# A change to a kernel

A Trainium2 kernel in Tile. Each change is traced through the code before it is run; then its result is given, and at the end why.

## The inputs

From the reference program:

~~~python
D_MODEL = 2048
BATCH = 1
SEQ = 256
DEPTH = 1
HEAD_DIM = 128
N_HEADS_DSA = 8
N_HEADS_MOBA = 8
KV_LATENT = 256
IDX_HEADS = 16
IDX_DIM = 64
DSA_TOPK_MAX = 256
MOBA_BLOCK = 256
MOBA_TOPK_MAX = 3
N_MEM = 256
N_HEADS_MEM = 4
D_FF = -(-8 * D_MODEL // (3 * 256)) * 256
ATTN_Q_BLOCK = 128
MOBA_Q_BLOCK = 64
DSA_WIDTH = N_HEADS_DSA * HEAD_DIM
MOBA_WIDTH = N_HEADS_MOBA * HEAD_DIM
MEM_WIDTH = N_HEADS_MEM * HEAD_DIM
SPLIT_SIZES = (DSA_WIDTH, KV_LATENT, IDX_HEADS * IDX_DIM, IDX_DIM, IDX_HEADS,
               MOBA_WIDTH, MOBA_WIDTH, MOBA_WIDTH, D_MODEL, D_MODEL)
IN_WIDTH = sum(SPLIT_SIZES)
ALPHA = (2.0 * DEPTH) ** 0.25
BETA = (8.0 * DEPTH) ** -0.25
LN_EPS = 1e-5
kernel_name = 'hybrid_dsa_moba_gated_deepnorm'
_drawn_inputs = setup_inputs
def setup_inputs(seed: int = 0) -> dict:
    key = jax.random.key(seed)
    ks = jax.random.split(key, 20)
    f32 = jnp.float32
    def nrm(k, shape, scale):
        return jax.random.normal(k, shape, f32) * scale
    v_off = sum(SPLIT_SIZES[:7])
    col_scale = jnp.ones((IN_WIDTH,), f32).at[v_off:v_off + MOBA_WIDTH].set(BETA)
    kv_scale = jnp.ones((2 * MEM_WIDTH,), f32).at[MEM_WIDTH:].set(BETA)
    return {
        'x': nrm(ks[0], (BATCH, SEQ, D_MODEL), 1.0),
        'mem': nrm(ks[1], (BATCH, N_MEM, D_MODEL), 1.0),
        'w_in': nrm(ks[2], (DEPTH, D_MODEL, IN_WIDTH), D_MODEL ** -0.5) * col_scale,
        'b_gate': nrm(ks[3], (DEPTH, 2, D_MODEL), 0.02),
        'kv_norm_g': 1.0 + nrm(ks[4], (DEPTH, KV_LATENT), 0.02),
        'idx_k_norm_g': 1.0 + nrm(ks[5], (DEPTH, IDX_DIM), 0.02),
        'idx_k_norm_b': nrm(ks[6], (DEPTH, IDX_DIM), 0.02),
        'w_uk': nrm(ks[7], (DEPTH, N_HEADS_DSA, HEAD_DIM, KV_LATENT), HEAD_DIM ** -0.5),
        'w_uv': nrm(ks[8], (DEPTH, N_HEADS_DSA, KV_LATENT, HEAD_DIM), BETA * KV_LATENT ** -0.5),
        'w_o_dsa': nrm(ks[9], (DEPTH, DSA_WIDTH, D_MODEL), BETA * DSA_WIDTH ** -0.5),
        'w_o_moba': nrm(ks[10], (DEPTH, MOBA_WIDTH, D_MODEL), BETA * MOBA_WIDTH ** -0.5),
        'w_out': nrm(ks[11], (DEPTH, D_MODEL, D_MODEL), BETA * D_MODEL ** -0.5),
        'w_q_mem': nrm(ks[12], (DEPTH, D_MODEL, MEM_WIDTH), D_MODEL ** -0.5),
        'w_kv_mem': nrm(ks[13], (DEPTH, D_MODEL, 2 * MEM_WIDTH), D_MODEL ** -0.5) * kv_scale,
        'w_o_mem': nrm(ks[14], (DEPTH, MEM_WIDTH, D_MODEL), BETA * MEM_WIDTH ** -0.5),
        'w_ffn_in': nrm(ks[15], (DEPTH, D_MODEL, 2 * D_FF), BETA * D_MODEL ** -0.5),
        'w_ffn_out': nrm(ks[16], (DEPTH, D_FF, D_MODEL), BETA * D_FF ** -0.5),
        'ln_g': 1.0 + nrm(ks[17], (DEPTH, 3, D_MODEL), 0.02),
        'ln_b': nrm(ks[18], (DEPTH, 3, D_MODEL), 0.02),
    }
def setup_inputs(seed=0):
    import zlib
    import numpy as np
    out = dict(_drawn_inputs(seed))
    spreads = {}
    factors = {'b_gate': 8.0, 'kv_norm_g': 8.0, 'idx_k_norm_g': 8.0, 'idx_k_norm_b': 8.0}
    for name, (base, spread) in spreads.items():
        noise = np.random.default_rng([zlib.crc32(name.encode()), seed]).standard_normal(out[name].shape)
        drawn = base * np.exp(spread * noise) if base else spread * noise
        out[name] = __import__('jax').numpy.asarray(drawn.astype(out[name].dtype))
    for name, factor in factors.items():
        out[name] = (out[name] * factor).astype(out[name].dtype)
    return out
~~~

## The kernel

This version passes the check below.

~~~python
from contextlib import ExitStack
import numpy as np
import concourse.bass as bass
import concourse.tile as tile
from concourse import mybir
from concourse._compat import with_exitstack
from concourse.masks import make_identity
F32 = mybir.dt.float32
F32R = mybir.dt.float32r
AF = mybir.ActivationFunctionType
ALU = mybir.AluOpType
AX = mybir.AxisListType
P = 128
S = 256
NT = S // P
D = 2048
ND = D // P
HD = 128
NH = 8
LAT = 256
IH = 16
IDIM = 64
TOPK = min(256, S // 4)
NMH = 4
DFF = 5632
C_QD, C_KV, C_QI = 0, 1024, 1280
C_KI, C_QM, C_KM, C_VM = 2304, 2384, 3408, 4432
C_GA, C_GB = 5456, 7504
ALPHA = float(2.0 ** 0.25)
EPS = 1e-5
SCALE = float(HD ** -0.5)
BIG = 1e30
TAKEN = -3e38
KC = 2
NTURN = 2
W = 512
class Side:
    def __init__(self):
        self.queue = []
    def add(self, gen):
        self.queue.append(gen)
    def step(self, n=1):
        while n > 0 and self.queue:
            try:
                next(self.queue[0])
                n -= 1
            except StopIteration:
                self.queue.pop(0)
    def finish(self):
        while self.queue:
            self.step(1)
@with_exitstack
def trunk(ctx: ExitStack, tc: tile.TileContext, a, out: bass.AP):
    nc = tc.nc
    const = ctx.enter_context(tc.tile_pool(name="const", bufs=1))
    big = ctx.enter_context(tc.tile_pool(name="big", bufs=14))
    stream = ctx.enter_context(tc.tile_pool(name="stream", bufs=3))
    work = ctx.enter_context(tc.tile_pool(name="work", bufs=2))
    acc = ctx.enter_context(tc.tile_pool(name="acc", bufs=4, space=bass.MemoryType.PSUM))
    aux = ctx.enter_context(tc.tile_pool(name="aux", bufs=4, space=bass.MemoryType.PSUM))
    dram = ctx.enter_context(tc.tile_pool(name="dram", bufs=6, space=bass.MemoryType.DRAM))
    side = Side()
    last = [None]
    later = []
    def flush():
        for g in list(later):
            try:
                next(g)
            except StopIteration:
                later.remove(g)
    count = [0]
    def nm(s):
        count[0] += 1
        return f"{s}_{count[0]}"
    def b8(dtype=F32R):
        return big.tile([P, D], dtype, tag="b8", name=nm("b8"))
    def ps_aux(dtype=F32):
        return aux.tile([P, W], dtype, tag="aux", name=nm("aux"))
    def ps_acc():
        return acc.tile([P, W], F32, tag="acc", name=nm("acc"))
    def stage(dtype=F32):
        return work.tile([P, W], dtype, tag="stage", name=nm("stage"), bufs=4)
    def f(ap):
        return ap.bitcast(F32)
    class Quad:
        def __init__(self, k=4, t=256):
            self.t = b8()
            self.mixed = False
            self.hi = self.t[:, :1024].rearrange("p (k t) -> p k t", k=k)
            self.lo = self.t[:, 1024:].rearrange("p (k t) -> p k t", k=k)
    def split(hi, lo, src, eng=None):
        nc.scalar.activation(hi, src, AF.Copy)
        (eng or nc.vector).tensor_tensor(lo, src, f(hi), op=ALU.subtract)
    ident = const.tile([P, P], F32, name="ident")
    make_identity(nc, ident)
    identr = const.tile([P, P], F32R, name="identr")
    nc.vector.tensor_copy(identr, ident)
    mhalf = const.tile([P, 1], F32, name="mhalf")
    nc.gpsimd.memset(mhalf, -0.5)
    dist, dsel = [], []
    for tt in range(NT):
        k = P * (tt + 1)
        di = const.tile([P, k], F32, name=f"dist{tt}")
        nc.gpsimd.iota(di, pattern=[[-1, k]], base=tt * P, channel_multiplier=1,
                       allow_small_or_imprecise_dtypes=True)
        nc.gpsimd.affine_select(out=di, in_=di, pattern=[[-1, k]], compare_op=ALU.is_ge, fill=BIG,
                                base=tt * P, channel_multiplier=1)
        dist.append(di)
        dsel.append(const.tile([P, k], F32, name=f"dsel{tt}"))
    def row_of(src, n, name):
        t = const.tile([P, n], F32, name=name)
        nc.sync.dma_start(t, src.partition_broadcast(P))
        return t
    def bias_chunk(src):
        t = work.tile([P, W], F32, tag="bias", name=nm("bias"), bufs=3)
        nc.sync.dma_start(t, src.partition_broadcast(P))
        return t
    def rstd(dst, var, scale):
        nc.gpsimd.tensor_scalar(dst, var, scale, EPS, op0=ALU.mult, op1=ALU.add)
        nc.gpsimd.tensor_tensor(dst, dst, mhalf, op=ALU.pow)
    def to_quad(q, tt, src):
        p = ps_aux()
        for i in range(4):
            nc.tensor.transpose(p[:, i * P:(i + 1) * P], src[:, i * P:(i + 1) * P], ident)
        sl = slice(tt * P, (tt + 1) * P)
        pv = p.rearrange("p (k t) -> p k t", k=4)
        split(q.hi[:, :, sl], q.lo[:, :, sl], pv)
    def later_quad(q, tt, src):
        to_quad(q, tt, src)
        yield
    def turn(q, src, mixed=True):
        q.mixed = mixed
        yield from turned(q.hi, q.lo, src, mixed)
    def turned(hi, lo, src, mixed):
        n = src.shape[0]
        t = work.tile([P, S // 32, P], F32, tag="turn", name=nm("turn"), bufs=NTURN)[:, :n // 32]
        for i in range(4):
            nc.sync.dma_start(t[32 * i:32 * i + 32], src[:, i * P:(i + 1) * P].rearrange("(t i) c -> i t c", i=32))
        yield
        tr = work.tile([P, 4, S], F32, tag="tr", name=nm("tr"))[:, :, :n]
        v = t.rearrange("p t (j k) -> p k t j", k=4) if mixed else t.rearrange("p t (k j) -> p k t j", k=4)
        for i in range(4):
            nc.vector.transpose(tr[:, i, :], v[:, i])
        nc.scalar.activation(hi, tr, AF.Copy)
        yield
        nc.vector.tensor_tensor(lo, tr, f(hi), op=ALU.subtract)
    def spill():
        return dram.tile([S, W], F32, tag="spill", name=nm("spill"))
    def keep(d, tt, src):
        nc.sync.dma_start(d[tt * P:(tt + 1) * P, :], src)
    def chunk_in(pieces, c, n, held=False, mixed=False, fine=None, eng=None):
        raw = stream.tile([P, KC, W], F32, tag="raw", name=nm("raw"), bufs=5)
        at = 0
        for w in pieces:
            m = w.shape[1]
            if mixed:
                g = c * KC // 4
                rows = w[g * W:(g + 1) * W, :].rearrange("(p k) n -> p k n", k=4)[:, c * KC % 4:c * KC % 4 + KC, :]
            else:
                rows = w[c * KC * P:(c + 1) * KC * P, :].rearrange("(k p) n -> p k n", p=P)
            for k in ([slice(i, i + 1) for i in range(KC)] if fine else [slice(0, KC)]):
                last[0] = nc.sync.dma_start(raw[:, k, at:at + m], rows[:, k, :])
                if fine:
                    next(fine, None)
            at += m
        t = b8() if held else stream.tile([P, D], F32R, tag="hl", name=nm("hl"), bufs=4)
        hi, lo = [t[:, i * KC * W:(i + 1) * KC * W].rearrange("p (k n) -> p k n", k=KC) for i in range(2)]
        for k in ([slice(i, i + 1) for i in range(KC)] if fine else [slice(0, KC)]):
            split(hi[:, k, :n], lo[:, k, :n], raw[:, k, :n], eng)
        return hi, lo
    def chunk_mm(o, act, tt, c, kts, n, w):
        hi, lo = w
        sl = slice(tt * P, (tt + 1) * P)
        for kk in range(KC):
            k = c * KC + kk
            q = act[k // 4]
            xh, xl = q.hi[:, k % 4, sl], q.lo[:, k % 4, sl]
            nc.tensor.matmul(o[:, :n], xh, hi[:, kk, :n], start=k == 0, stop=False)
            nc.tensor.matmul(o[:, :n], xh, lo[:, kk, :n], start=False, stop=False)
            nc.tensor.matmul(o[:, :n], xl, hi[:, kk, :n], start=False, stop=k == kts - 1)
    def product(act, pieces, steps=1, before=None, first=None, seq=0, stream_seq=0, done=None):
        n = sum(w.shape[1] for w in pieces)
        kts = pieces[0].shape[0] // P
        nchunk = kts // KC
        out = [ps_acc() for _ in range(NT)]
        for c in range(nchunk - seq):
            w = chunk_in(pieces, c, n, mixed=act[c * KC // 4].mixed, fine=first if c == 0 else None)
            if first is not None and c == 0:
                for _ in first:
                    pass
            if before is not None:
                before(c)
            for tt in range(NT):
                chunk_mm(out[tt], act, tt, c, kts, n, w)
            flush()
            side.step(steps)
        if seq:
            ws = []
            for i, c in enumerate(range(nchunk - seq, nchunk)):
                ws.append(chunk_in(pieces, c, n, held=i >= stream_seq, mixed=act[c * KC // 4].mixed, eng=nc.gpsimd if i % 4 == 2 else None))
                chunk_mm(out[0], act, 0, c, kts, n, ws[-1])
                side.step(steps)
            done(0, out[0])
            for i, c in enumerate(range(nchunk - seq, nchunk)):
                chunk_mm(out[1], act, 1, c, kts, n, ws[i])
                side.step(steps)
            done(1, out[1])
        elif done is not None:
            for tt in range(NT):
                done(tt, out[tt])
        return out
    def mm3(o, lh, ll, rh, rl, start, stop):
        nc.tensor.matmul(o, lh, rh, start=start, stop=False)
        nc.tensor.matmul(o, lh, rl, start=False, stop=False)
        nc.tensor.matmul(o, ll, rh, start=False, stop=stop)
    x, mem = a["x"][0], a["mem"][0]
    w_in = a["w_in"][0]
    xT = [Quad() for _ in range(4)]
    def load_x(c):
        if c % 2 and c < 6:
            j = (c + 1) // 2
            for _ in turn(xT[j], x[:, j * W:(j + 1) * W]):
                pass
    def first_x():
        raw = stream.tile([P, NT, W], F32, tag="raw", name=nm("raw"), bufs=5)
        for tt in range(NT):
            nc.sync.dma_start(raw[:, tt, :], x[tt * P:(tt + 1) * P, :W])
            yield
            to_quad(xT[0], tt, raw[:, tt, :])
    x0 = first_x()
    next(x0)
    ukT, uv = [], []
    def latent_weights():
        raw = b8(F32)
        rows = a["w_uk"][0].rearrange("h d c -> (h d) c")
        for i in range(4):
            nc.sync.dma_start(raw[32 * i:32 * i + 32].rearrange("p (t c) -> p t c", c=LAT // 4),
                              rows[:, i * LAT // 4:(i + 1) * LAT // 4].rearrange("(t i) c -> i t c", i=32))
        rawv = b8(F32)
        for cc in range(2):
            nc.sync.dma_start(rawv[:, cc * 1024:(cc + 1) * 1024].rearrange("p (h d) -> p h d", h=NH),
                              a["w_uv"][0].rearrange("h (c k) d -> k c h d", k=2)[cc])
        yield
        for cc in range(2):
            q = b8()
            tr = work.tile([P, 4, S], F32, tag="tr", name=nm("tr")).rearrange("p k t -> p (k t)")
            v = raw.rearrange("p (t j k) -> p k t j", k=2, j=32)[:, cc]
            for g in range(4):
                nc.vector.transpose(tr[:, g * S:(g + 1) * S], v[:, g * 8:(g + 1) * 8])
            split(q[:, :1024], q[:, 1024:], tr)
            ukT.append(q)
            yield
        for cc in range(2):
            q = b8()
            split(q[:, :1024], q[:, 1024:], rawv[:, cc * 1024:(cc + 1) * 1024])
            uv.append(q)
            yield
    qi = []
    for g in range(2):
        if g == 1:
            side.add(latent_weights())
        ps = product(xT, [w_in[:, C_QI + g * W:C_QI + (g + 1) * W]], before=load_x if g == 0 else None, first=x0 if g == 0 else None)
        t = b8().rearrange("p (h t) -> p h t", h=8)
        for tt in range(NT):
            sl = slice(tt * P, (tt + 1) * P)
            qs = work.tile([P, 8, 2, IDIM], F32R, tag="tr", name=nm("tr"))
            pv = ps[tt].rearrange("p (h d) -> p h d", h=8)
            split(qs[:, :, 0, :], qs[:, :, 1, :], pv)
            for i in range(2):
                p = ps_aux(F32R)
                for j in range(4):
                    nc.tensor.transpose(p[:, j * P:(j + 1) * P],
                                        qs[:, i * 4 + j, :, :].rearrange("p a b -> p (a b)"), identr)
                pt = f(p).rearrange("p (h t) -> p h t", h=4)
                nc.scalar.activation(t[:, i * 4:i * 4 + 4, sl], pt, AF.Copy)
        qi.append(t)
    kvg = row_of(a["kv_norm_g"][0], LAT, "kvg")
    kig = row_of(a["idx_k_norm_g"][0], IDIM, "kig")
    kib = row_of(a["idx_k_norm_b"][0], IDIM, "kib")
    widx = const.tile([P, NT, IH], F32, name="widx")
    ckv = [stage()[:, :LAT] for _ in range(NT)]
    ckT = const.tile([P, 2, 2, S], F32R, name="ckT")
    kiA = const.tile([P, S], F32R, name="kiA")
    kiB = const.tile([P, S], F32R, name="kiB")
    ps = product(xT, [w_in[:, C_KV:C_QI], w_in[:, C_KI:C_QM]])
    for tt in range(NT):
        sl = slice(tt * P, (tt + 1) * P)
        p = ps[tt]
        junk = stage()
        ssq = work.tile([P, 1], F32, tag="ssq", name=nm("ssq"))
        nc.scalar.activation(junk[:, :LAT], p[:, :LAT], AF.Square, accum_out=ssq)
        r = work.tile([P, 1], F32, tag="rst", name=nm("rst"))
        rstd(r, ssq, 1.0 / LAT)
        nc.vector.scalar_tensor_tensor(ckv[tt], p[:, :LAT], r, kvg, op0=ALU.mult, op1=ALU.mult)
        st = work.tile([P, 6], F32, tag="st1", name=nm("st1"))
        mv = work.tile([P, 2], F32, tag="mv1", name=nm("mv1"))
        nc.vector.bn_stats(st, p[:, LAT:LAT + IDIM])
        nc.vector.bn_aggr(mv, st)
        r2 = work.tile([P, 1], F32, tag="rst2", name=nm("rst2"))
        rstd(r2, mv[:, 1:2], 1.0)
        kn = work.tile([P, IDIM], F32, tag="kn", name=nm("kn"))
        nc.vector.tensor_scalar(kn, p[:, LAT:LAT + IDIM], mv[:, 0:1], r2, op0=ALU.subtract, op1=ALU.mult)
        nc.vector.tensor_tensor(kn, kn, kig, op=ALU.mult)
        nc.vector.tensor_tensor(kn, kn, kib, op=ALU.add)
        nc.scalar.activation(widx[:, tt, :], p[:, LAT + IDIM:LAT + IDIM + IH], AF.Copy, scale=float(IH ** -0.5))
        ks = work.tile([P, 2, 2, IDIM], F32R, tag="ks", name=nm("ks"), bufs=1)
        nc.vector.tensor_copy(ks[:, 0, 0, :], kn)
        nc.vector.tensor_tensor(ks[:, 0, 1, :], kn, f(ks[:, 0, 0, :]), op=ALU.subtract)
        nc.vector.tensor_copy(ks[:, 1, 1, :], f(ks[:, 0, 0, :]))
        nc.vector.tensor_copy(ks[:, 1, 0, :], f(ks[:, 0, 1, :]))
        pk = ps_aux(F32R)
        for i in range(2):
            nc.tensor.transpose(pk[:, i * P:(i + 1) * P], ks[:, i, :, :].rearrange("p a b -> p (a b)"), identr)
        nc.vector.tensor_copy(kiA[:, sl], f(pk[:, 0:P]))
        nc.vector.tensor_copy(kiB[:, sl], f(pk[:, P:2 * P]))
        pc = ps_aux()
        for cc in range(2):
            nc.tensor.transpose(pc[:, cc * P:(cc + 1) * P], ckv[tt].rearrange("p (c k) -> p k c", k=2)[:, cc], ident)
        split(ckT[:, 0, :, sl], ckT[:, 1, :, sl], pc[:, :2 * P].rearrange("p (c t) -> p c t", c=2))
    khT, vh = [], []
    def latent_heads():
        for g in range(2):
            q = Quad()
            for i in range(2):
                p = ps_aux()
                for j in range(2):
                    h = g * 4 + i * 2 + j
                    for cc in range(2):
                        w = ukT[cc]
                        mm3(p[:, j * S:(j + 1) * S], w[:, h * P:(h + 1) * P], w[:, 1024 + h * P:1024 + (h + 1) * P],
                            ckT[:, 0, cc, :], ckT[:, 1, cc, :], cc == 0, cc == 1)
                pv = p.rearrange("p (k t) -> p k t", k=2)
                split(q.hi[:, 2 * i:2 * i + 2, :], q.lo[:, 2 * i:2 * i + 2, :], pv)
                yield
            khT.append(q)
        for g in range(2):
            q = Quad(k=2)
            for kt in range(NT):
                sl = slice(kt * P, (kt + 1) * P)
                p = ps_aux()
                for cc in range(2):
                    w = uv[cc]
                    mm3(p, ckT[:, 0, cc, sl], ckT[:, 1, cc, sl], w[:, g * W:(g + 1) * W],
                        w[:, 1024 + g * W:1024 + (g + 1) * W], cc == 0, cc == 1)
                split(q.hi[:, kt, :], q.lo[:, kt, :], p)
                yield
            vh.append(q)
    side.add(latent_heads())
    def heads(act, col, wsrc, steps=1, near=False):
        ps = product(act, [wsrc[:, col:col + W]], steps)
        q = Quad()
        d = None if near else spill()
        for tt in range(NT):
            s = stage()
            if near:
                nc.scalar.activation(s, ps[tt], AF.Copy)
                later.append(later_quad(q, tt, s))
            else:
                nc.scalar.activation(s.rearrange("p (a h j) -> p a h j", a=4, h=4),
                                     ps[tt].rearrange("p (h a j) -> p a h j", a=4, h=4), AF.Copy)
                keep(d, tt, s)
        if not near:
            later.append(turn(q, d, False))
        return q
    def attention(q, kT, v, bias, slopes, oT, causal):
        width = 384 if causal else 512
        PT = [b8()[:, :4 * width].rearrange("p (h t) -> p h t", h=4) for _ in range(2)]
        ss = []
        for tt in range(NT):
            sl = slice(tt * P, (tt + 1) * P)
            nk = P * (tt + 1) if causal else S
            per = W // nk
            s = work.tile([P, 4, S], F32, tag="s", name=nm("s"))[:, :, :nk]
            mx = work.tile([P, 4], F32, tag="mx", name=nm("mx"), bufs=4)
            sm = work.tile([P, 4], F32, tag="sm", name=nm("sm"), bufs=4)
            ss.append((s, mx, sm, nk))
            for b in range(4 // per):
                p = ps_aux()
                for j in range(per):
                    h = b * per + j
                    mm3(p[:, j * nk:(j + 1) * nk], q.hi[:, h, sl], q.lo[:, h, sl],
                        kT.hi[:, h, :nk], kT.lo[:, h, :nk], True, True)
                if bias is not None:
                    for j in range(per):
                        h = b * per + j
                        nc.vector.scalar_tensor_tensor(s[:, h, :], bias[tt], -slopes[h] / SCALE,
                                                       p[:, j * nk:(j + 1) * nk], op0=ALU.mult, op1=ALU.add)
                else:
                    nc.scalar.activation(s[:, b * per:(b + 1) * per, :],
                                         p.rearrange("p (h k) -> p h k", h=per), AF.Copy)
                yield
        for s, mx, sm, nk in ss:
            nc.vector.tensor_reduce(mx, s, axis=AX.X, op=ALU.max)
            nc.gpsimd.tensor_scalar(mx, mx, -SCALE, None, op0=ALU.mult)
        yield
        for s, mx, sm, nk in ss:
            for h in range(4):
                nc.scalar.activation(s[:, h, :], s[:, h, :], AF.Exp, bias=mx[:, h:h + 1], scale=SCALE,
                                     accum_out=sm[:, h:h + 1])
            nc.vector.reciprocal(sm, sm)
            yield
            if not causal:
                for h in range(4):
                    nc.vector.tensor_scalar(s[:, h, :], s[:, h, :], sm[:, h:h + 1], None, op0=ALU.mult)
        if causal:
            ds = [spill() for _ in range(NT)]
            for tt, (s, mx, sm, nk) in enumerate(ss):
                for kt in range(nk // P):
                    st = stage()
                    for h in range(4):
                        nc.vector.tensor_scalar(st.rearrange("p (a h j) -> p h a j", a=4, h=4)[:, h],
                                                s[:, h, kt * P:(kt + 1) * P].rearrange("p (a j) -> p a j", a=4),
                                                sm[:, h:h + 1], None, op0=ALU.mult)
                    keep(ds[kt], tt, st)
                    yield
            yield
            yield
            for kt in range(NT):
                sl = slice(kt * S, kt * S + S - kt * P)
                yield from turned(PT[0][:, :, sl], PT[1][:, :, sl], ds[kt][kt * P:], False)
                yield
        else:
            yield
            yield
        for tt, (s, mx, sm, nk) in enumerate([] if causal else ss):
            nkt = nk // P
            for b in range(nkt):
                p = ps_aux()
                hs = 4 // nkt
                for j in range(hs):
                    for kt in range(nkt):
                        o = (j * nkt + kt) * P
                        nc.tensor.transpose(p[:, o:o + P], s[:, b * hs + j, kt * P:(kt + 1) * P], ident)
                for kt in range(nkt):
                    pv = p.rearrange("p (h k t) -> p h k t", h=hs, k=nkt)[:, :, kt, :]
                    dst = [x[:, b * hs:(b + 1) * hs, kt * S + tt * P:kt * S + (tt + 1) * P] for x in PT]
                    split(dst[0], dst[1], pv)
                yield
        while not v:
            yield
        v = v[0]
        for b in range(2):
            p = ps_aux()
            for j in range(2):
                h = b * 2 + j
                o = p[:, j * S:(j + 1) * S]
                hs = slice(h * HD, (h + 1) * HD)
                vv = [(v.hi[:, kt, hs], v.lo[:, kt, hs]) for kt in range(NT)]
                mm3(o, vv[0][0], vv[0][1], PT[0][:, h, 0:S], PT[1][:, h, 0:S], True, False)
                if causal:
                    mm3(o[:, P:], vv[1][0], vv[1][1], PT[0][:, h, S:], PT[1][:, h, S:], False, True)
                else:
                    mm3(o, vv[1][0], vv[1][1], PT[0][:, h, S:], PT[1][:, h, S:], False, True)
            split(oT.hi[:, 2 * b:2 * b + 2, :], oT.lo[:, 2 * b:2 * b + 2, :], p.rearrange("p (h t) -> p h t", h=2))
            yield
    SLOPES = [2.0 ** (-8.0 * (i + 1) / NH) for i in range(NH)]
    qd = [None, None]
    oTa = [None, None]
    def dsa():
        for tt in range(NT):
            nk = P * (tt + 1)
            per = W // nk
            sl = slice(tt * P, (tt + 1) * P)
            sc = work.tile([P, S], F32, tag="score", name=nm("score"), bufs=1)[:, :nk]
            for b in range(IH // per):
                p = ps_aux()
                for j in range(per):
                    h = b * per + j
                    lhsT = qi[h // 8][:, h % 8, sl]
                    o = p[:, j * nk:(j + 1) * nk]
                    nc.tensor.matmul(o, lhsT, kiA[:, :nk], start=True, stop=False)
                    nc.tensor.matmul(o, lhsT, kiB[:, :nk], start=False, stop=True)
                r = stage()
                nc.scalar.activation(r, p, AF.Relu, scale=float(IDIM ** -0.5))
                for j in range(per):
                    h = b * per + j
                    w = widx[:, tt, h:h + 1]
                    rj = r[:, j * nk:(j + 1) * nk]
                    if h == 0:
                        nc.vector.tensor_scalar(sc, rj, w, None, op0=ALU.mult)
                    else:
                        nc.vector.scalar_tensor_tensor(sc, rj, w, sc, op0=ALU.mult, op1=ALU.add)
                yield
            nc.gpsimd.affine_select(out=sc, in_=sc, pattern=[[-1, nk]], compare_op=ALU.is_ge, fill=-BIG,
                                    base=tt * P, channel_multiplier=1)
            m8 = work.tile([P, 8], F32, tag="m8", name=nm("m8"))
            for _ in range(TOPK // 8):
                nc.vector.max(m8, sc)
                nc.vector.match_replace(sc, m8, sc, TAKEN)
                yield
            nc.vector.tensor_scalar(sc, sc, -2e38, BIG, op0=ALU.is_gt, op1=ALU.mult)
            nc.vector.tensor_tensor(dsel[tt], sc, dist[tt], op=ALU.max)
            yield
        for g in range(2):
            oTa[g] = Quad()
            yield from attention(qd[g], khT[g], [vh[g]], dsel, SLOPES[4 * g:4 * g + 4], oTa[g], True)
    for g in range(2):
        qd[g] = heads(xT, C_QD + g * W, w_in)
    side.finish()
    side.add(dsa())
    ma = [b8(F32) for _ in range(NT)]
    for j in range(4):
        bias = bias_chunk(a["b_gate"][0][0, j * W:(j + 1) * W])
        ps = product(xT, [w_in[:, C_GA + j * W:C_GA + (j + 1) * W]], 2)
        for tt in range(NT):
            nc.vector.tensor_tensor(ma[tt][:, j * W:(j + 1) * W], ps[tt], bias, op=ALU.add)
    oTb = [None, None]
    def moba(g, q, k, v):
        oTb[g] = Quad()
        yield from attention(q, k, [v], dist, SLOPES[4 * g:4 * g + 4], oTb[g], True)
    def values(act, col, wsrc, steps=1):
        ps = product(act, [wsrc[:, col:col + W]], steps)
        q = Quad(k=2)
        for tt in range(NT):
            split(q.hi[:, tt, :], q.lo[:, tt, :], ps[tt])
        return q
    for g in range(2):
        qm = heads(xT, C_QM + g * W, w_in, 2)
        km = heads(xT, C_KM + g * W, w_in, 2)
        vm = values(xT, C_VM + g * W, w_in, 2)
        side.add(moba(g, qm, km, vm))
        if g == 0:
            pass
    while oTa[1] is None or any(gen.__name__ == "dsa" for gen in side.queue):
        side.step(1)
    for tt in range(NT):
        nc.scalar.activation(ma[tt], ma[tt], AF.Sigmoid)
    for j in range(4):
        cs = slice(j * W, (j + 1) * W)
        ps = product(oTa, [a["w_o_dsa"][0][:, cs]], 2)
        for tt in range(NT):
            nc.vector.tensor_tensor(ma[tt][:, cs], ma[tt][:, cs], ps[tt], op=ALU.mult)
    mT = []
    for j in range(4):
        cs = slice(j * W, (j + 1) * W)
        bias = bias_chunk(a["b_gate"][0][1, cs])
        pg = product(xT, [w_in[:, C_GB + j * W:C_GB + (j + 1) * W]], 2)
        gb = []
        for tt in range(NT):
            g = stage()
            nc.vector.tensor_tensor(g, pg[tt], bias, op=ALU.add)
            gb.append(g)
        side.finish()
        for g in gb:
            nc.scalar.activation(g, g, AF.Sigmoid)
        ps = product(oTb, [a["w_o_moba"][0][:, cs]], 2)
        q = Quad()
        d = spill()
        for tt in range(NT):
            g = gb[tt]
            nc.vector.tensor_tensor(g, g, ps[tt], op=ALU.mult)
            nc.vector.tensor_tensor(g, g, ma[tt][:, cs], op=ALU.add)
            keep(d, tt, g)
        later.append(turn(q, d))
        q.mixed = True
        mT.append(q)
    tok = []
    def load_row(dst, src):
        for i in range(2):
            cs = slice(i * D // 2, (i + 1) * D // 2)
            with tc.issue_after(last[0].ins):
                nc.sync.dma_start(dst[:, cs], src[:, cs])
            yield
            yield
    def load_tok():
        for tt in range(NT):
            tok.append(b8(F32))
            yield from load_row(tok[tt], x[tt * P:(tt + 1) * P, :])
    class Norm:
        def __init__(self, i):
            self.i = i
            self.rows = []
            self.stats = [work.tile([P, 4, 6], F32, tag="lnst", name=nm("lnst")) for _ in range(NT)]
            self.quads = None
        def load(self):
            for src in (a["ln_g"], a["ln_b"]):
                self.rows.append(b8(F32))
                yield from load_row(self.rows[-1], src[0][self.i].partition_broadcast(P))
        def add(self, tt, j, p):
            cs = slice(j * W, (j + 1) * W)
            nc.vector.scalar_tensor_tensor(tok[tt][:, cs], tok[tt][:, cs], ALPHA, p, op0=ALU.mult, op1=ALU.add)
            nc.vector.bn_stats(self.stats[tt][:, j, :], tok[tt][:, cs])
        def scales(self, tt):
            mv = work.tile([P, 2], F32, tag="lnmv", name=nm("lnmv"))
            nc.vector.bn_aggr(mv, self.stats[tt])
            r = work.tile([P, 1], F32, tag="lnr", name=nm("lnr"))
            rstd(r, mv[:, 1:2], 1.0)
            m = work.tile([P, 1], F32, tag="lnm", name=nm("lnm"))
            nc.vector.tensor_scalar(m, mv[:, 0:1], r, -1.0, op0=ALU.mult, op1=ALU.mult)
            return r, m
        def block(self, tt, j, sc):
            cs = slice(j * W, (j + 1) * W)
            t = tok[tt][:, cs]
            nc.scalar.activation(t, t, AF.Identity, bias=sc[1], scale=sc[0])
            nc.vector.tensor_tensor(t, t, self.rows[0][:, cs], op=ALU.mult)
            eng = nc.vector if self.i > 0 and j % 2 else nc.gpsimd
            eng.tensor_tensor(t, t, self.rows[1][:, cs], op=ALU.add)
        def run(self, tts, lag):
            if self.quads is None:
                self.quads = [Quad() for _ in range(4)]
            sc = {tt: self.scales(tt) for tt in tts}
            todo = [(tt, j) for j in range(4) for tt in tts]
            for i in range(len(todo) + lag):
                if i < len(todo):
                    tt, j = todo[i]
                    self.block(tt, j, sc[tt])
                if i >= lag:
                    tt, j = todo[i - lag]
                    to_quad(self.quads[j], tt, tok[tt][:, j * W:(j + 1) * W])
                yield
        def finish(self, tt):
            mv = work.tile([P, 2], F32, tag="lnmv", name=nm("lnmv"))
            nc.vector.bn_aggr(mv, self.stats[tt])
            r = work.tile([P, 1], F32, tag="lnr", name=nm("lnr"))
            rstd(r, mv[:, 1:2], 1.0)
            m = work.tile([P, 1], F32, tag="lnm", name=nm("lnm"))
            nc.vector.tensor_scalar(m, mv[:, 0:1], r, -1.0, op0=ALU.mult, op1=ALU.mult)
            for j in range(4):
                cs = slice(j * W, (j + 1) * W)
                t = tok[tt][:, cs]
                if j == 0:
                    nc.vector.tensor_scalar(t, t, mv[:, 0:1], r, op0=ALU.subtract, op1=ALU.mult)
                else:
                    nc.scalar.activation(t, t, AF.Identity, bias=m, scale=r)
            for j in range(4):
                cs = slice(j * W, (j + 1) * W)
                t = tok[tt][:, cs]
                nc.vector.tensor_tensor(t, t, self.rows[0][:, cs], op=ALU.mult)
                eng = nc.vector if j % 2 else nc.gpsimd
                eng.tensor_tensor(t, t, self.rows[1][:, cs], op=ALU.add)
                nc.sync.dma_start(out[0, tt * P:(tt + 1) * P, cs], t)
    mem_quads = []
    def load_mem():
        for j in range(4):
            q = Quad()
            with tc.issue_after(last[0].ins):
                g = turn(q, mem[:, j * W:(j + 1) * W])
                next(g)
            mem_quads.append(q)
            yield
            for _ in g:
                yield
            yield
    n1 = Norm(0)
    side.add(load_tok())
    side.add(n1.load())
    for j in range(4):
        cs = slice(j * W, (j + 1) * W)
        ps = product(mT, [a["w_out"][0][:, cs]])
        for tt in range(NT):
            n1.add(tt, j, ps[tt])
        if j == 1:
            side.add(load_mem())
    side.finish()
    w_kv = a["w_kv_mem"][0]
    side.add(n1.run(range(NT), 6))
    side.step(2)
    kc = heads(mem_quads, 0, w_kv, 2)
    side.finish()
    x1T = n1.quads
    n2 = Norm(1)
    side.add(n2.load())
    qc = heads(x1T, 0, a["w_q_mem"][0], near=True)
    oTc = Quad()
    vcs = []
    side.add(attention(qc, kc, vcs, None, None, oTc, False))
    vcs.append(values(mem_quads, NMH * HD, w_kv, 2))
    wo = a["w_o_mem"][0]
    ws = {}
    def wo_chunk(j, c):
        if (j, c) not in ws:
            ws[j, c] = chunk_in([wo[:, j * W:(j + 1) * W]], c, W, held=True)
        return ws[j, c]
    for i in range(2):
        wo_chunk(i // 2, i % 2)
    side.finish()
    for tt in range(NT):
        for j in range(4):
            p = ps_acc()
            kts = NMH * HD // P
            for c in range(kts // KC):
                chunk_mm(p, [oTc], tt, c, kts, W, wo_chunk(j, c))
            n2.add(tt, j, p)
            side.step(2)
        side.finish()
        side.add(n2.run([tt], 4))
        side.step(1)
    x2T = n2.quads
    hT = []
    wf = a["w_ffn_in"][0]
    for j in range(DFF // W):
        gs = []
        def gate(tt, p):
            g = stage()
            nc.scalar.activation(g, p, AF.Silu)
            gs.append(g)
        if j == 0:
            product(x2T, [wf[:, j * W:(j + 1) * W]], seq=8, stream_seq=3, done=gate)
            side.finish()
        else:
            product(x2T, [wf[:, j * W:(j + 1) * W]], done=gate)
        pu = product(x2T, [wf[:, DFF + j * W:DFF + (j + 1) * W]])
        q = Quad()
        d = spill()
        for tt in range(NT):
            nc.vector.tensor_tensor(gs[tt], gs[tt], pu[tt], op=ALU.mult)
            keep(d, tt, gs[tt])
        later.append(turn(q, d))
        q.mixed = True
        hT.append(q)
    n3 = Norm(2)
    side.add(n3.load())
    for j in range(4):
        def finish(tt, p):
            n3.add(tt, j, p)
            if j == 3:
                n3.finish(tt)
        product(hT, [a["w_ffn_out"][0][:, j * W:(j + 1) * W]], seq=8 if j == 3 else 0, stream_seq=3, done=finish)
_INS = ["x", "mem", "w_in", "b_gate", "kv_norm_g", "idx_k_norm_g", "idx_k_norm_b", "w_uk", "w_uv", "w_o_dsa",
        "w_o_moba", "w_out", "w_q_mem", "w_kv_mem", "w_o_mem", "w_ffn_in", "w_ffn_out", "ln_g", "ln_b"]
def program(shapes):
    import concourse.bacc as bacc
    nc = bacc.Bacc("TRN2", target_bir_lowering=False, num_devices=1, dynamic_dma_scratch_size=2048)
    a = {n: nc.dram_tensor(f"in_{n}", s, F32, kind="ExternalInput").ap() for n, s in shapes.items()}
    out = nc.dram_tensor("out_0", (1, S, D), F32, kind="ExternalOutput").ap()
    with tile.TileContext(nc, schedule_with_timeline_sim=True) as tc:
        trunk(tc, a, out)
    return nc
def kernel(**inputs):
    from concourse.bass_utils import run_bass_kernel_spmd
    arrays = {n: np.ascontiguousarray(inputs[n]) for n in _INS}
    nc = program({n: v.shape for n, v in arrays.items()})
    r = run_bass_kernel_spmd(nc, [{f"in_{n}": v for n, v in arrays.items()}], core_ids=[0])
    return r.results[0]["out_0"]
~~~

## The check

Each version is built for the chip and then run in the instruction-level simulator with its race detector on. The run must end, and the outputs must be finite and agree with the reference within bounds. A version can fail by a data race, a semaphore race, a deadlock, NaN or inf, wrong values, a read of memory that it has not written, or a refusal by the build. The simulator fills memory that was never written with NaN and refuses most reads of bytes that still belong to an earlier tile. Tile gives a tile its slot at its first write; tiles of one tag take their slots in the order in which the code first writes them, while other ready work may be reordered; a deadlock over slots is found when the kernel is built.

## Change 1, to the kernel above

~~~diff
--- before.py
+++ after.py
@@ -32,7 +32,7 @@
 BIG = 1e30
 TAKEN = -3e38
 KC = 2
-NTURN = 2
+NTURN = 3
 W = 512
 class Side:
     def __init__(self):
@@ -53,7 +53,7 @@
 def trunk(ctx: ExitStack, tc: tile.TileContext, a, out: bass.AP):
     nc = tc.nc
     const = ctx.enter_context(tc.tile_pool(name="const", bufs=1))
-    big = ctx.enter_context(tc.tile_pool(name="big", bufs=14))
+    big = ctx.enter_context(tc.tile_pool(name="big", bufs=13))
     stream = ctx.enter_context(tc.tile_pool(name="stream", bufs=3))
     work = ctx.enter_context(tc.tile_pool(name="work", bufs=2))
     acc = ctx.enter_context(tc.tile_pool(name="acc", bufs=4, space=bass.MemoryType.PSUM))
@@ -137,7 +137,7 @@
         for i in range(4):
             nc.sync.dma_start(t[32 * i:32 * i + 32], src[:, i * P:(i + 1) * P].rearrange("(t i) c -> i t c", i=32))
         yield
-        tr = work.tile([P, 4, S], F32, tag="tr", name=nm("tr"))[:, :, :n]
+        tr = work.tile([P, 4, S], F32, tag="tr", name=nm("tr"), bufs=3)[:, :, :n]
         v = t.rearrange("p t (j k) -> p k t j", k=4) if mixed else t.rearrange("p t (k j) -> p k t j", k=4)
         for i in range(4):
             nc.vector.transpose(tr[:, i, :], v[:, i])
@@ -243,7 +243,7 @@
         yield
         for cc in range(2):
             q = b8()
-            tr = work.tile([P, 4, S], F32, tag="tr", name=nm("tr")).rearrange("p k t -> p (k t)")
+            tr = work.tile([P, 4, S], F32, tag="tr", name=nm("tr"), bufs=3).rearrange("p k t -> p (k t)")
             v = raw.rearrange("p (t j k) -> p k t j", k=2, j=32)[:, cc]
             for g in range(4):
                 nc.vector.transpose(tr[:, g * S:(g + 1) * S], v[:, g * 8:(g + 1) * 8])
@@ -263,7 +263,7 @@
         t = b8().rearrange("p (h t) -> p h t", h=8)
         for tt in range(NT):
             sl = slice(tt * P, (tt + 1) * P)
-            qs = work.tile([P, 8, 2, IDIM], F32R, tag="tr", name=nm("tr"))
+            qs = work.tile([P, 8, 2, IDIM], F32R, tag="tr", name=nm("tr"), bufs=3)
             pv = ps[tt].rearrange("p (h d) -> p h d", h=8)
             split(qs[:, :, 0, :], qs[:, :, 1, :], pv)
             for i in range(2):
@@ -595,18 +595,25 @@
             nc.vector.tensor_tensor(t, t, self.rows[0][:, cs], op=ALU.mult)
             eng = nc.vector if self.i > 0 and j % 2 else nc.gpsimd
             eng.tensor_tensor(t, t, self.rows[1][:, cs], op=ALU.add)
-        def run(self, tts, lag):
+        def run(self, tts, lag, far=()):
             if self.quads is None:
                 self.quads = [Quad() for _ in range(4)]
             sc = {tt: self.scales(tt) for tt in tts}
             todo = [(tt, j) for j in range(4) for tt in tts]
+            spills = {j: spill() for j in far}
             for i in range(len(todo) + lag):
                 if i < len(todo):
                     tt, j = todo[i]
                     self.block(tt, j, sc[tt])
+                    if j in far:
+                        keep(spills[j], tt, tok[tt][:, j * W:(j + 1) * W])
                 if i >= lag:
                     tt, j = todo[i - lag]
-                    to_quad(self.quads[j], tt, tok[tt][:, j * W:(j + 1) * W])
+                    if j not in far:
+                        to_quad(self.quads[j], tt, tok[tt][:, j * W:(j + 1) * W])
+                    elif tt == tts[-1]:
+                        for _ in turn(self.quads[j], spills[j]):
+                            yield
                 yield
         def finish(self, tt):
             mv = work.tile([P, 2], F32, tag="lnmv", name=nm("lnmv"))
@@ -653,7 +660,7 @@
             side.add(load_mem())
     side.finish()
     w_kv = a["w_kv_mem"][0]
-    side.add(n1.run(range(NT), 6))
+    side.add(n1.run(range(NT), 6, (2, 3)))
     side.step(2)
     kc = heads(mem_quads, 0, w_kv, 2)
     side.finish()
~~~

### Trace

1. The diff, hunk by hunk.
 - `NTURN = 3`: tag `turn` in pool `work` goes from 2 to 3 slots of [P, 8, 128] F32, 4096 B each.
 - `big` goes from `bufs=14` to `bufs=13`: tag `b8`, [P, 2048] of 4 bytes, 8192 B a slot.
 - Three `tr` sites (`turned`, `latent_weights`, `qs`) get `bufs=3`: 4096 B a slot.
 - `Norm.run` gains `far`. Its columns go through a `spill()` DRAM tile and `turn`, not through `to_quad`.
 - The `n1.run` call passes `(2, 3)`.

2. Space. `turn` adds 4096 B, `tr` adds 4096 B and `big` gives back 8192 B, so the net change per partition is 0. `qs` is [P, 8, 2, 64] F32R, also 4096 B. All three sites that make tag `tr` carry the same `bufs=3`. Nothing grows.

3. The `far` path: does `turn` read whole data? `todo` is (0,0),(1,0),(0,1),…,(0,3),(1,3). `spills[2]` is written at i=4 and i=5 by `keep`. With lag 6 the pair (1,2) comes at i=11, where `tt == tts[-1]` (1, since `range(2)[-1]` is 1) starts `turn(self.quads[2], spills[2])`. Pair (1,3) comes at i=13, after `keep` at i=6 and i=7. Every read of the spill follows both halves in code, and Tile orders them as a DRAM tile dependency.

4. Does the row layout match the weights? `turn` sets `q.mixed = True`, and `product` passes `mixed=act[c * KC // 4].mixed`. For x1T, c=4..7 gives quads 2 and 3, so `chunk_in` takes rows by `"(p k) n -> p k n"`, k=4. `turned` uses `"p t (j k) -> p k t j"`, the same mapping (column = 4p+k) that mT uses. `side.finish()` runs before `x1T = n1.quads` is used, so the flag is already set. The `n2.run` calls leave `far` at `()`. The values agree.

5. Operands of the new work: DMA SBUF to DRAM, DMA back, `nc.vector.transpose` on 32-row blocks, an activation and a subtract, all F32 forms that mT already goes through. `keep` reads `tok` after `block`, and the later writes of `tok` in `n2.add` are tracked. The DRAM spills alive there are two here plus one for kc.

6. The removed `b8` slot: does 13 suffice early on? At the end of the first `C_GA` product: xT 4, qi 2, khT 2, vh 2, qd 2, then `ma[0]` and `ma[1]`, which is 14. `dsa` has taken 16 steps, and qi is last read about step 21. So `ma[1]` must wait for qi[0]. The reads of qi in `dsa` need only tags `aux`, `stage` and `score`, and the next `C_GA` product takes the other two `acc` slots. None of that waits for `ma[1]`, and other ready work may go ahead. A delay, not a cycle.

7. Middle of the kernel. During `w_o_dsa`: xT 4, ma 2, oTa 2, oTb[0], vm, PT 2, oTb[1] = 13. At the qc product: mem 4, tok 2, x1T 4, n2 rows 2, kc 1 = 13. With all `wo` chunks held: tok 2, rows 2, oTc 1, chunks 8 = 13. At the first FFN product, held 5, x2T 4, tok 2, rows 2 = 13. Each of these just fits.

8. The FFN loop. x2T 4 and tok 2 leave 7 slots, so hT[0..6] fit and the first write of hT[7] waits for x2T. Can x2T die? Its readers are the gate and up products, which use `hl`, `raw`, `acc`, `stage` and `spill`. The waiting turns hold `tr` slots only (hT[7], hT[8] and hT[9] fill three), and each `turn` slot frees after its transposes, so the spills drain. The products finish, x2T frees 4 slots, and hT[7], hT[8], hT[9] take three. Live now: tok 2 + hT[0..9] 10 = 12, one slot free.

9. Who takes that slot? After j=10 `later` holds the turn of hT[10], and `side.add(n3.load())` follows. In the first `w_ffn_out` product (default `steps=1`, `seq=0`), each chunk does `flush()` then `side.step(steps)`:
 - c=0, `flush`: `turned` issues its DMAs into the `turn` tile; no `b8` write.
 - c=0, `side.step`: `self.rows.append(b8(F32))` and `nc.sync.dma_start(dst[:, cs], src[:, cs])`, the first write of row 0.
 - c=1, `flush`: `nc.scalar.activation(hi, tr, AF.Copy)`, the first write of hT[10].
 Tiles of tag `b8` are first written in code order, so row 0 takes slot 13 and hT[10] comes next, as the 14th. The second row follows.

10. Can anything free a slot for hT[10]? The 13 holders:
 - tok[0], tok[1]: read and written by `n3.add` and `n3.finish` to the end.
 - row 0: read only in `n3.finish`, at j=3.
 - hT[0..9]: each is read in all four `w_ffn_out` products. The earliest last read is hT[0], at j=3, c=0 and c=1.
 So hT[10] must wait for j=3 matmuls.

11. Can the j=3 matmuls run ahead? `acc` has 4 slots. The j=0 product takes two, and chunks c=20 and 21 (`act[k // 4]` with k=40..43, quad 10) need hT[10] before `done` reads and releases them. The j=1 product takes the other two and stalls on the same chunks. The `acc` tiles of j=2 and j=3 therefore get no slot. hT[0] is never released, hT[10] gets no slot, and the j=0 tiles are never released. The cycle is closed. The old 14 slots gave hT[10] the last one, and only the second row had to wait for j=3.

12. Does reordering help? It would have to put hT[10] before row 0, against the code order of one tag. Even then row 0 could wait harmlessly, but the order rules that out. `tc.issue_after(last[0].ins)` only holds the row back further, behind a weight DMA; it does not let hT[10] pass. The extra `turn` and `tr` slots hold copies outside `b8` and do not supply hT[10]'s storage, which the matmuls read.

13. Weighing. The `far` path closes in order, layout and space. The loss of one `b8` slot leaves 2 + 11 + 1 = 14 tiles needed together at the first `w_ffn_out` product against 13, and the `acc` limit blocks escape. This does not depend on timing, and it would be found when the kernel is built. The forecast is a deadlock over slots.

Verdict before the run: it deadlocks (chance of passing: 7 in 100).

### Result

The version deadlocked.

~~~text
DeadlockException: Deadlock detected!
Tile b8_1383_9441 (needed by I-9497, InstActivation from kernel.py::144) is waiting for a slot of tag 'b8' of pool 'big' (bufs=13); all of that tag's slots are held by b8_1005_6759, b8_1047_7057, b8_1089_7355, b8_1131_7653, b8_1173_7951, b8_1215_8249, b8_1257_8547, b8_1299_8845, b8_1341_9143, b8_1392_9473, b8_689_4608, b8_699_4686, b8_963_6461.
Tile hl_1486_10231 (needed by I-10232, InstActivation from kernel.py::92) is waiting for a slot of tag 'hl' of pool 'stream' (bufs=4); all of that tag's slots are held by hl_1434_9811, hl_1436_9828, hl_1480_10191, hl_1482_10208.
Tile raw_1495_10314 (needed by I-10315, InstDMACopy from kernel.py::162) is waiting for a slot of tag 'raw' of pool 'stream' (bufs=5); all of that tag's slots are held by raw_1485_10229, raw_1487_10246, raw_1489_10263, raw_1491_10280, raw_1493_10297.
If the tiles on a line above must be live at the same time, raise bufs= for their tag or give some of them another tag.
  line 739, in kernel: nc = program({n: v.shape for n, v in arrays.items()})
  line 733, in program: with tile.TileContext(nc, schedule_with_timeline_sim=True) as tc:
~~~

## Trying a fix

Steps 9 to 11 found this: b8_1383_9441 is hT[10], refused at I-9497 with bufs=13, and b8_1392_9473 is row 0 of n3, unread before j=3. The `hl` and `raw` waits follow. Row 0 must be first written after hT[10], once j=3 frees hT[0].

~~~diff
--- before.py
+++ after.py
@@ -717,6 +717,7 @@
         hT.append(q)
     n3 = Norm(2)
-    side.add(n3.load())
     for j in range(4):
+        if j == 3:
+            side.add(n3.load())
         def finish(tt, p):
             n3.add(tt, j, p)
~~~

Through j=2 the tag holds tok 2 and hT 11, exactly 13. At j=3 the rows are first written at c=0 and c=4 in code and wait only for hT[0] and hT[1], whose readers use `hl`. Later tok 2, rows 2, hT[7..10] 4 and held chunks 5 again make 13. Space is unchanged. The remaining risks are this exact fit and the `far` path, whose values the deadlock left untested. Chance of passing: 90 in 100.

The patched version passed the check.

The pass confirms that 13 slots suffice once `n3.load()` is queued at j=3, and that the `far` path stays within the bounds; that version was not run on a chip. The patch cures the fault for the check and keeps every line of the change. It gives up starting row 0's load during the j=0 to j=2 products. Queuing the load at j=1 would also put its first write after `hT[10]` in code order.

## Why change 1 failed

The rule comes from the check's text: tiles of one tag take their slots in the order in which the code first writes them. A tile that nothing reads until late must therefore not be first written ahead of one that earlier work needs, unless a slot is left for both or comes free without that earlier work. Before the change the fourteenth `b8` slot was that spare: `hT[10]` took it, and only the second row had to wait for j=3.

On a chip. The build stops while the instructions are being ordered, so no program exists and nothing reaches a chip.

The trace in hindsight. The forecast was right, and by the cause reported. Steps 9 to 11 decided it, and they hold. Step 11 blocked the escape with the four `acc` slots. The message also names `hl` (4 slots) and `raw` (5 slots), whose waiting tiles likely belong to j=2: a second barrier that the step left out, behind the same cycle. The deadlock did not test the `far` path of steps 3 to 5; the patched version keeps that path and passes, so its values are within the bounds. The doubts of steps 6 to 8 are settled as far as slots go, since the patched version passes with the same 13.

To carry over. When a tag loses a slot, count its live tiles at every phase. Where the count exceeds the slots, find which tile is first written last, and whether a holder can be released without it.
